# A change to a kernel

A Trainium2 kernel in Tile. Each change is traced through the code before it is run; then its result is given, and at the end why.

## The inputs

From the reference program:

~~~python
D_MODEL = 1024
BATCH = 1
SEQ = 256
DEPTH = 1
HEAD_DIM = 64
A_GROUPS = ((128, 1), (512, 4), (2048, 16))
A_HEADS_PER_GROUP = 2
A_HEADS = A_HEADS_PER_GROUP * len(A_GROUPS)
B_HEADS = 6
B_KV_HEADS = 2
B_GROUP = B_HEADS // B_KV_HEADS
C_HEADS = 4
N_HEADS = A_HEADS + B_HEADS + C_HEADS
MIX_WIDTH = N_HEADS * HEAD_DIM
NSA_CMP_BLOCK = 32
NSA_CMP_STRIDE = 16
NSA_CMP_HIDDEN = 256
NSA_SLC_BLOCK = 64
NSA_SLC_TOPK = 16
NSA_WINDOW = 512
MOBA_BLOCK = 256
MOBA_TOPK = 3
REL_BUCKETS = 32
REL_MAX_DIST = 128
D_FF = 2816
CONV_WIDTH = 3
BAND_BLOCK = 128
SEL_Q_CHUNK = 32
RMS_EPS = 1e-6
NEG_INF = -1e30
FORCE_BONUS = 1e4
ATTN_SCALE = HEAD_DIM ** -0.5
IN_SPLITS = ((A_HEADS * HEAD_DIM,) * 3 + (B_HEADS * HEAD_DIM,) + (B_KV_HEADS * HEAD_DIM,) * 6
             + (B_HEADS * 3,) + (C_HEADS * HEAD_DIM,) * 3 + (3 * D_MODEL,))
IN_COLS = sum(IN_SPLITS)
kernel_name = 'hybrid_dilated_nsa_moba_convffn'
_drawn_inputs = setup_inputs
def setup_inputs(seed: int = 0) -> dict:
    key = jax.random.key(seed)
    k = jax.random.split(key, 18)
    def nrm(kk, shape, scale):
        return jax.random.normal(kk, shape, jnp.float32) * scale
    two_ff = 2 * D_FF
    cmp_in = NSA_CMP_BLOCK * HEAD_DIM
    return {
        'x': nrm(k[0], (BATCH, SEQ, D_MODEL), 1.0),
        'rel_bias': nrm(k[1], (REL_BUCKETS, N_HEADS), 0.3),
        'norm_mix': 1.0 + nrm(k[2], (DEPTH, D_MODEL), 0.01),
        'w_in': nrm(k[3], (DEPTH, D_MODEL, IN_COLS), D_MODEL ** -0.5),
        'cmp_pe_k': nrm(k[4], (DEPTH, NSA_CMP_BLOCK, HEAD_DIM), 0.1),
        'cmp_w1_k': nrm(k[5], (DEPTH, cmp_in, NSA_CMP_HIDDEN), cmp_in ** -0.5),
        'cmp_w2_k': nrm(k[6], (DEPTH, NSA_CMP_HIDDEN, HEAD_DIM), NSA_CMP_HIDDEN ** -0.5),
        'cmp_pe_v': nrm(k[7], (DEPTH, NSA_CMP_BLOCK, HEAD_DIM), 0.1),
        'cmp_w1_v': nrm(k[8], (DEPTH, cmp_in, NSA_CMP_HIDDEN), cmp_in ** -0.5),
        'cmp_w2_v': nrm(k[9], (DEPTH, NSA_CMP_HIDDEN, HEAD_DIM), NSA_CMP_HIDDEN ** -0.5),
        'w_branch': nrm(k[10], (DEPTH, MIX_WIDTH, D_MODEL), MIX_WIDTH ** -0.5),
        'w_out': nrm(k[11], (DEPTH, D_MODEL, D_MODEL), D_MODEL ** -0.5),
        'norm_ffn': 1.0 + nrm(k[12], (DEPTH, D_MODEL), 0.01),
        'w_up': nrm(k[13], (DEPTH, D_MODEL, two_ff), D_MODEL ** -0.5),
        'conv_w': nrm(k[14], (DEPTH, CONV_WIDTH, two_ff), CONV_WIDTH ** -0.5),
        'conv_b': nrm(k[15], (DEPTH, two_ff), 0.01),
        'w_down': nrm(k[16], (DEPTH, D_FF, D_MODEL), D_FF ** -0.5),
        'norm_final': 1.0 + nrm(k[17], (D_MODEL,), 0.01),
    }
def setup_inputs(seed=0):
    import zlib
    import numpy as np
    out = dict(_drawn_inputs(seed))
    spreads = {}
    factors = {'norm_mix': 8.0,
     'cmp_pe_k': 8.0,
     'cmp_pe_v': 5.042,
     'norm_ffn': 7.846,
     'conv_b': 7.759,
     'norm_final': 5.739}
    for name, (base, spread) in spreads.items():
        noise = np.random.default_rng([zlib.crc32(name.encode()), seed]).standard_normal(out[name].shape)
        drawn = base * np.exp(spread * noise) if base else spread * noise
        out[name] = jnp.asarray(drawn.astype(out[name].dtype))
    for name, factor in factors.items():
        out[name] = (out[name] * factor).astype(out[name].dtype)
    return out
~~~

## The kernel

This version passes the check below.

~~~python
import math
from contextlib import ExitStack
import numpy as np
import concourse.bass as bass
import concourse.tile as tile
from concourse import mybir
from concourse._compat import with_exitstack
F32 = mybir.dt.float32
F32R = mybir.dt.float32r
AF = mybir.ActivationFunctionType
ALU = mybir.AluOpType
AX = mybir.AxisListType
P = 128
WARM = 6
S = 256
D = 1024
KC = D // P
DFF = 2816
NFF = DFF // P
NEG = -1e30
EPS = 1e-6
NT = S // P
C_AQ, C_AK, C_AV = 0, 384, 768
C_BQ, C_BKC, C_BVC, C_BKS, C_BVS, C_BKW, C_BVW, C_BG = 1152, 1536, 1664, 1792, 1920, 2048, 2176, 2304
C_CQ, C_CK, C_CV, C_MG = 2322, 2578, 2834, 3090
A_ID, A_GM, A_N = 0, 128, 136
B_SEL, B_MK, B_PE, B_CONV, B_W2, B_N = 0, 96, 160, 192, 368, 624
R_RB, R_OH, R_MK, R_N = 0, 16, 400, 784
def _constants():
    p = np.arange(P)
    sel = np.zeros((P, 96), np.float32)
    sel[p, np.where(p < 64, p % 32, 32 + p % 32 // 16 * 32 + p % 16)] = 1.0
    mk = np.zeros((P, 64), np.float32)
    for t in range(NT):
        pos = t * P + p
        for b in range(16):
            ok = (b < 15) & (b * 16 + 31 <= pos)
            mk[:, t * 32 + b] = np.where(ok, 0.0, NEG)
            mk[:, t * 32 + 16 + b] = ok
    dist = np.arange(384) - 127
    n = np.maximum(dist, 0)
    nf = np.maximum(n, 1).astype(np.float32)
    large = 16 + (np.log(nf / np.float32(16)) / np.float32(math.log(8.0)) * np.float32(16)).astype(np.int32)
    bucket = np.where(n < 16, n, np.minimum(large, 31))
    onehot = (bucket[None, :] == np.arange(32)[:, None]).astype(np.float32)
    mask = np.zeros((32, 384), np.float32)
    for h in range(16):
        ok = dist >= 0
        if h < 2:
            ok = ok & (dist <= 128)
        elif h < 4:
            ok = ok & (dist % 4 == 0)
        elif h < 6:
            ok = ok & (dist % 16 == 0)
        mask[h] = np.where(ok, 0.0, NEG)
    return np.eye(P, dtype=np.float32), sel, mk, onehot, mask
def _unit_list():
    rows = [(0, D)]
    out = [(f"a{i}", "w_in", rows, [(C_AQ + 256 * i, 256)]) for i in range(3)]
    out.append(("kvc", "w_in", rows, [(C_BKC, 256)]))
    out += [(f"v1{i}", "w_in", [(512 * i, 512)], [(C_AV, 384), (C_BVS, 128)]) for i in range(2)]
    heads = [(C_BQ + 64 * h, 64) for h in (0, 3, 1, 4, 2, 5)]
    out.append(("b0", "w_in", rows, heads[:4]))
    out.append(("b1", "w_in", rows, heads[4:] + [(C_BKS, 128)]))
    out += [(f"v2{i}", "w_in", [(512 * i, 512)], [(C_BVW, 146), (C_CV, 256)]) for i in range(2)]
    out.append(("b2", "w_in", rows, [(C_BKW, 128)]))
    out += [(f"c{i}", "w_in", rows, [(C_CQ + 256 * i, 256)]) for i in range(2)]
    mixed = [(0, 384)] + [(384 + 64 * h, 64) for h in (0, 3, 1, 4, 2, 5)] + [(768, 256)]
    for i in range(4):
        out += [(f"g{i}{b}", "w_in", rows, [(C_MG + D * b + 256 * i, 256)]) for b in range(3)]
        out.append((f"br{i}", "w_branch", mixed, [(256 * i, 256)]))
        out.append((f"wo{i}", "w_out", [(256 * i, 256)], [(0, D)]))
    for i in range(NFF // 2):
        out.append((f"fa{i}", "w_up", rows, [(256 * i, 256)]))
        out.append((f"fu{i}", "w_up", rows, [(DFF + 256 * i, 256)]))
        out.append((f"fd{i}", "w_down", [(256 * i, 256)], [(0, D)]))
    return out
def _unit_places():
    at, places = 0, {}
    for name, _, rows, cols in _unit_list():
        k, n = sum(r for _, r in rows) // P, sum(c for _, c in cols)
        places[name] = (at, k, n)
        at += P * k * n
    return places, at
def _laid_out(a):
    places, size = _unit_places()
    wts = np.empty(size, np.float32)
    for name, src, rows, cols in _unit_list():
        at, k, n = places[name]
        w = a[src][0]
        w = np.concatenate([w[r:r + m] for r, m in rows], 0) if len(rows) > 1 else w[rows[0][0]:sum(rows[0])]
        w = np.concatenate([w[:, c:c + m] for c, m in cols], 1)
        wts[at:at + P * k * n] = w.reshape(k, P, n).transpose(1, 0, 2).ravel()
    w1 = np.stack([a["cmp_w1_k"][0].reshape(8, 2, P, 256), a["cmp_w1_v"][0].reshape(8, 2, P, 256)], 1)
    w1 = w1.reshape(8, 4, P, 256).transpose(0, 2, 1, 3)
    eye, sel, mk, onehot, mask = _constants()
    turn = lambda v: v.reshape(-1, P).T
    conv = np.concatenate([a["conv_w"][0], a["conv_b"]], 0)
    w2 = np.stack([a["cmp_w2_k"][0], a["cmp_w2_v"][0]]).reshape(2, 2, P, 64).transpose(2, 0, 1, 3).reshape(P, 256)
    small_a = np.concatenate([eye, turn(a["norm_mix"])], 1)
    small_b = np.concatenate([sel, mk, turn(a["cmp_pe_k"]), turn(a["cmp_pe_v"]),
                              turn(conv), w2], 1)
    table = np.concatenate([a["rel_bias"], onehot, mask], 1)
    return dict(x=a["x"][0], small_a=small_a, small_b=small_b, table=table, w1=w1, wts=wts,
                norms=np.stack([a["norm_ffn"][0], a["norm_final"]]))
@with_exitstack
def decoder_layer(ctx: ExitStack, tc, x, small_a, small_b, table, w1, wts, norms, out):
    nc = tc.nc
    out = out[0]
    places, _ = _unit_places()
    const = ctx.enter_context(tc.tile_pool(name="const", bufs=1))
    act_pool = ctx.enter_context(tc.tile_pool(name="acts", bufs=1))
    wpool = ctx.enter_context(tc.tile_pool(name="wts", bufs=1))
    small = ctx.enter_context(tc.tile_pool(name="small", bufs=4))
    dram = ctx.enter_context(tc.tile_pool(name="dram", bufs=1, space=bass.MemoryType.DRAM))
    psg = ctx.enter_context(tc.tile_pool(name="psg", bufs=2, space=bass.MemoryType.PSUM))
    half = const.tile([P, 1], F32, name="half")
    nc.vector.memset(half, -0.5)
    warm = const.tile([P, 1], F32, name="warm")
    nc.scalar.activation(warm, half, AF.Exp)
    xs = act_pool.tile([P, NT, D], F32, name="xs")
    sa_ = const.tile([P, A_N], F32, name="small_a")
    nc.sync.dma_start(xs[:, 0, :], x[0:P, :])
    nc.sync.dma_start(sa_, small_a)
    nc.sync.dma_start(xs[:, 1, :], x[P:S, :])
    ident, g_mix = sa_[:, A_ID:A_ID + P], sa_[:, A_GM:A_GM + KC]
    UW = 2048
    wpools = [(wpool, 4, 2)]
    turns = [0, 0]
    def next_tile(dtype, name, which):
        names = [w for w in wpools for _ in range(w[which])]
        pool = names[turns[which - 1] % len(names)]
        return pool[0].tile([P, UW], dtype, name=name, bufs=pool[which])
    def raw_tile():
        t = next_tile(F32, "raw", 1)
        turns[0] += 1
        return t
    def square_mean(src, junk, tag):
        ss = small.tile([P, 1], F32, name="ss" + tag)
        nc.scalar.activation(junk, src, AF.Square, scale=D ** -0.5, accum_out=ss)
        return ss
    def rstd_of(sums, tag):
        ms = small.tile([P, 1], F32, name="ms" + tag)
        if len(sums) == 1:
            nc.vector.tensor_scalar_add(ms, sums[0], EPS)
        else:
            nc.vector.tensor_scalar(ms, sums[0], sums[1], EPS, op0=ALU.add, op1=ALU.add)
        r = small.tile([P, 1], F32, name="rs" + tag)
        nc.gpsimd.tensor_tensor(r, ms, half, op=ALU.pow)
        return r
    K_ORDER = [0, 4, 1, 5, 2, 6, 3, 7]
    def turned_norm(t, src, r, g, hi, lo, pools, xn, engines):
        Q = D // 4
        for q, eng in enumerate(engines):
            sl = slice(q * Q, (q + 1) * Q)
            if eng == "v":
                nc.vector.tensor_scalar_mul(xn[:, sl], src[:, sl], r)
            else:
                nc.scalar.activation(xn[:, sl], src[:, sl], AF.Copy, scale=r)
        ps = [p.tile([P, 512], F32, name=n) for p, n in pools]
        for j in range(KC):
            c = K_ORDER[j]
            o = ps[j % len(ps)][:, j // len(ps) * P:(j // len(ps) + 1) * P]
            nc.tensor.transpose(o, xn[:, c * P:(c + 1) * P], ident)
            sl = slice(t * P, (t + 1) * P)
            nc.scalar.activation(hi[:, c, sl], o, AF.Copy, scale=g[:, c:c + 1])
            nc.vector.scalar_tensor_tensor(lo[:, c, sl], o, g[:, c:c + 1], hi[:, c, sl].bitcast(F32),
                                           op0=ALU.mult, op1=ALU.subtract)
    def normed_tiles():
        return [act_pool.tile([P, KC, S], F32R, name="hn_" + w) for w in ("hi", "lo")]
    class Unit:
        def __init__(self, name, cuts=1):
            at, k, n = places[name]
            self.size = k * n
            self.raw = raw_tile()
            self.parts = next_tile(F32R, "whi", 2), next_tile(F32R, "wlo", 2)
            turns[1] += 1
            src = wts[at:at + P * k * n].rearrange("(p n) -> p n", p=P)
            for i in range(cuts):
                sl = slice(k * n * i // cuts, k * n * (i + 1) // cuts)
                nc.sync.dma_start(self.raw[:, sl], src[:, sl])
            self.views = [t[:, :k * n].rearrange("p (k n) -> p k n", k=k) for t in self.parts]
        def hi(self, i, steps):
            sl = slice(self.size * i // steps, self.size * (i + 1) // steps)
            nc.scalar.activation(self.parts[0][:, sl], self.raw[:, sl], AF.Copy)
        def lo(self, i, steps, eng=None):
            sl = slice(self.size * i // steps, self.size * (i + 1) // steps)
            (eng or nc.vector).tensor_sub(self.parts[1][:, sl], self.raw[:, sl], self.parts[0][:, sl].bitcast(F32))
        def split(self, steps, eng):
            for i in range(steps):
                self.hi(i, steps)
                self.lo(i, steps, eng)
            return self.views
    def unit(name, steps=2, eng=None):
        return Unit(name).split(steps, eng)
    def mm3(ps, ah, al, bh, bl, start, stop):
        nc.tensor.matmul(ps, al, bh, start=start, stop=False)
        nc.tensor.matmul(ps, ah, bl, start=False, stop=False)
        nc.tensor.matmul(ps, ah, bh, start=False, stop=stop)
    mix = ctx.enter_context(tc.tile_pool(name="mix", bufs=1))
    o_hi = mix.tile([P, KC, S], F32R, name="o_hi")
    o_lo = mix.tile([P, KC, S], F32R, name="o_lo")
    mixer = ctx.enter_context(ExitStack())
    qkv = mixer.enter_context(tc.tile_pool(name="qkv", bufs=1))
    att = mixer.enter_context(tc.tile_pool(name="att", bufs=1))
    ps_s = mixer.enter_context(tc.tile_pool(name="ps_s", bufs=2, space=bass.MemoryType.PSUM))
    ps_t = mixer.enter_context(tc.tile_pool(name="ps_t", bufs=2, space=bass.MemoryType.PSUM))
    ps_o = mixer.enter_context(tc.tile_pool(name="ps_o", bufs=2, space=bass.MemoryType.PSUM))
    idle = att.tile([P, 384], F32, name="tt", bufs=3)[:, :S]
    nc.gpsimd.memset(idle, 0.0)
    pt = psg.tile([P, 512], F32, name="g")
    for i in range(WARM):
        nc.tensor.matmul(pt[:, :S], idle[:, :P], idle, start=True, stop=True)
    h_hi, h_lo = normed_tiles()
    xn = [act_pool.tile([P, D], F32, name=f"xn{t}") for t in range(NT)]
    ps8 = [p.tile([P, 512], F32, name=n)[:, :S] for _ in range(2)
           for p, n in ((psg, "g"), (ps_s, "s"), (ps_t, "t"), (ps_o, "o"))]
    u_a0 = Unit("a0", cuts=2)
    with tc.manual_schedule(engines={mybir.EngineType.Activation, mybir.EngineType.DVE, mybir.EngineType.Pool}):
        for t in range(NT):
            r = rstd_of([square_mean(xs[:, t, :], xn[t], f"m{t}")], f"m{t}")
            for i in range(2):
                sl = slice(i * 512, (i + 1) * 512)
                nc.vector.tensor_scalar_mul(xn[t][:, sl], xs[:, t, sl], r)
            for c in range(KC):
                nc.tensor.transpose(ps8[c][:, t * P:(t + 1) * P], xn[t][:, c * P:(c + 1) * P], ident)
        u_a0.hi(0, 2)
        nc.vector.tensor_copy(u_a0.parts[0][:, 1024:2048], u_a0.raw[:, 1024:2048])
        for c in range(KC):
            nc.scalar.activation(h_hi[:, c, :], ps8[c], AF.Copy, scale=g_mix[:, c:c + 1])
        for i in range(2):
            u_a0.lo(i, 2, nc.gpsimd)
        for c in range(KC):
            nc.vector.scalar_tensor_tensor(h_lo[:, c, :], ps8[c], g_mix[:, c:c + 1], h_hi[:, c, :].bitcast(F32),
                                           op0=ALU.mult, op1=ALU.subtract)
    def chunk_T(view, pool=psg):
        ps = pool.tile([P, 512], F32, name="g")[:, :S]
        for i, k in enumerate(K_ORDER):
            mm3(ps, view(0, k), view(1, k), h_hi[:, k, :], h_lo[:, k, :], i == 0, i == KC - 1)
        return ps
    def chunks_hi_first(views, pss):
        for a, b in ((0, h_hi), (0, h_lo), (1, h_hi)):
            for view, ps in zip(views, pss):
                for k in range(KC):
                    nc.tensor.matmul(ps, view(a, k), b[:, k, :], start=(a == 0 and b is h_hi and k == 0),
                                     stop=(a == 1 and k == KC - 1))
    def to_sbuf(ps, name, scale=1.0):
        o = qkv.tile([P, S], F32, name=name)
        nc.scalar.activation(o, ps, AF.Copy, scale=scale)
        return o
    def plain(u, c):
        return lambda part, k: u[part][:, k, c * P:(c + 1) * P]
    def proj_V(unit_name, n, name):
        v = qkv.tile([P, NT, n], F32, name=name)
        pss = [psg.tile([P, 512], F32, name="g") for _ in range(NT)]
        for i in range(2):
            u = unit(f"{unit_name}{i}")
            for t in range(NT):
                for k in range(4):
                    kk = 4 * i + k
                    mm3(pss[t][:, :n], h_hi[:, kk, t * P:(t + 1) * P], h_lo[:, kk, t * P:(t + 1) * P],
                        u[0][:, k, :], u[1][:, k, :], kk == 0, kk == KC - 1)
        for t in range(NT):
            nc.vector.tensor_copy(v[:, t, :], pss[t][:, :n])
        return v
    aT = []
    for i in range(3):
        if i == 0:
            u = u_a0.views
            pss = [p.tile([P, 512], F32, name=n)[:, :S] for p, n in ((psg, "g"), (ps_s, "s"))]
            chunks_hi_first([plain(u, c) for c in range(2)], pss)
        else:
            u = unit(f"a{i}")
            pss = [chunk_T(plain(u, c)) for c in range(2)]
        for c in range(2):
            j = 2 * i + c
            aT.append(to_sbuf(pss[c], f"aT{j}", 0.125 if j < 3 else 1.0))
    T = qkv.tile([P, 16, 256], F32, name="T")
    def spare():
        return att.tile([P, 384], F32, name="tt", bufs=3)
    tb = mix.tile([P, 4, S], F32, name="gl", bufs=4).rearrange("p a b -> p (a b)")[:32, :R_N]
    nc.sync.dma_start(tb, table)
    sb_ = const.tile([P, B_N], F32, name="small_b")
    nc.sync.dma_start(sb_, small_b)
    sel = sb_[:, B_SEL:B_SEL + 96]
    pe = [sb_[:, B_PE + 16 * w:B_PE + 16 * w + 16] for w in range(2)]
    vec_c = sb_[:, B_CONV:B_CONV + 176].rearrange("p (w c) -> p w c", w=4)
    w2 = sb_[:, B_W2:B_W2 + 256].rearrange("p (w c d) -> p w c d", w=2, c=2)
    pt = psg.tile([P, 512], F32, name="g")
    nc.tensor.matmul(pt[:16, :384], tb[:, R_RB:R_RB + 16], tb[:, R_OH:R_OH + 384], start=True, stop=True)
    dm = spare()[:16, :]
    nc.vector.tensor_add(dm, pt[:16, :384], tb[:16, R_MK:R_MK + 384])
    tvd = dram.tile([16, 384], F32, name="tvd")
    nc.gpsimd.dma_start(tvd, dm)
    base = tvd[:, :]
    for h0, h1 in ((0, 6), (6, 16)):
        nc.gpsimd.dma_start(T[:, h0:h1, :], bass.AP(tensor=base.tensor, offset=base.offset + 384 * h0,
                                                  ap=[[1, P], [384, h1 - h0], [1, 256]]))
    def bias(h, j0, j1):
        b = T[:, h, 255 - j0:256 - j0]
        return bass.AP(tensor=b.tensor, offset=b.offset, ap=[list(b.ap[0]), [-1, j1 - j0]])
    u = unit("kvc")
    flat = att.tile([P, 2, 16, 32], F32, name="flat")
    nc.vector.memset(flat, 0.0)
    for w in range(2):
        ps = chunk_T(plain(u, w))
        for kv in range(2):
            for odd in range(2):
                rows = slice(64 * odd, 64 * odd + 64)
                src = ps[64 * kv:64 * kv + 64, odd:odd + 1]
                src = bass.AP(tensor=src.tensor, offset=src.offset, ap=[list(src.ap[0]), [2, 16], [16, 15]])
                nc.vector.tensor_add(flat[rows, w, :, kv * 16:kv * 16 + 15], src,
                                     pe[w][rows, :, None].to_broadcast([64, 16, 15]))
    V1 = proj_V("v1", 512, "V1")
    def scores(q, k):
        pss = [ps_s.tile([P, 512], F32, name="s")[:, :384] for _ in range(2)]
        for q0, k1, o in ((0, P, slice(0, 128)), (P, S, slice(128, 384))):
            for i in range(2):
                rows = slice(64 * i, 64 * i + 64)
                nc.tensor.matmul(pss[i][:, o], q[rows, q0:q0 + P], k[rows, 0:k1], start=True, stop=True)
        return pss
    def add_max(dst, ps, bias, m):
        nc.vector.tensor_tensor_reduce(dst, ps, bias, op0=ALU.add, op1=ALU.max, scale=1.0,
                                       scalar=-3e38, accum_out=m)
    def transposed(blocks):
        ps = ps_t.tile([P, 512], F32, name="t")[:, :384]
        for i, b in enumerate(blocks):
            nc.tensor.transpose(ps[:, i * P:(i + 1) * P], b, ident)
        o = att.tile([P, 384], F32, name="pT", bufs=6)
        nc.scalar.activation(o, ps, AF.Copy)
        return o
    def o_tile():
        return ps_o.tile([P, 512], F32, name="o")[:, :S]
    def pv(po, terms, more=()):
        steps = []
        for pT, v, v0 in terms:
            steps.append([(slice(0, S), v[:, 0, v0[h]:v0[h] + 64], pT[h][:, 0:256]) for h in range(2)])
            steps.append([(slice(P, S), v[:, 1, v0[h]:v0[h] + 64], pT[h][:, 256:384]) for h in range(2)])
        steps += [[(slice(0, S), *m[h]) for h in range(2)] for m in more]
        with tc.manual_schedule(engines={mybir.EngineType.PE}):
            for i, step in enumerate(steps):
                for h in (1, 0):
                    cols, a, b = step[h]
                    nc.tensor.matmul(po[64 * h:64 * h + 64, cols], a, b, start=i == 0, stop=i == len(steps) - 1)
    def put_o(po, c):
        nc.scalar.activation(o_hi[:, c, :], po, AF.Copy)
        nc.vector.tensor_sub(o_lo[:, c, :], po, o_hi[:, c, :].bitcast(F32))
    def softmax(ps, h, gate=None):
        t = spare()
        m = small.tile([P, 2], F32, name="m")
        z = small.tile([P, 2], F32, name="z")
        nm = small.tile([P, 2], F32, name="nm")
        for i, (a, b) in enumerate(((0, 128), (128, 384))):
            add_max(t[:, a:b], ps[:, a:b], bias(h, 0 if i else 128, 256), m[:, i:i + 1])
        nc.vector.tensor_scalar_mul(nm, m, -1.0)
        for i, (a, b) in enumerate(((0, 128), (128, 384))):
            nc.scalar.activation(t[:, a:b], t[:, a:b], AF.Exp, bias=nm[:, i:i + 1],
                                 accum_out=z[:, i:i + 1])
        r = small.tile([P, 2], F32, name="r")
        if gate is not None:
            nc.vector.tensor_mul(z, z, gate)
        nc.vector.reciprocal(r, z)
        for i, (a, b) in enumerate(((0, 128), (128, 384))):
            nc.vector.tensor_scalar_mul(t[:, a:b], t[:, a:b], r[:, i:i + 1])
        return transposed([t[:, 0:128], t[:, 128:256], t[:, 256:384]])
    a_pT = {}
    t0 = [att.tile([P, 3, 128], F32, name="t0", bufs=2) for _ in range(2)]
    t1 = [att.tile([P, 3, 256], F32, name="t1", bufs=2) for _ in range(2)]
    m = [small.tile([P, 6], F32, name="m6") for _ in range(2)]
    for g in range(3):
        for hh, ps in enumerate(scores(aT[g], aT[3 + g])):
            add_max(t0[hh][:, g, :], ps[:, 0:128], bias(2 * g + hh, 128, 256), m[hh][:, g:g + 1])
            add_max(t1[hh][:, g, :], ps[:, 128:384], bias(2 * g + hh, 0, 256), m[hh][:, 3 + g:4 + g])
    for hh in range(2):
        nm = small.tile([P, 2], F32, name="nm")
        z = small.tile([P, 2], F32, name="z")
        r = small.tile([P, 2], F32, name="r")
        nc.vector.tensor_reduce(nm, m[hh].rearrange("p (a b) -> p a b", a=2), axis=AX.X, op=ALU.max)
        nc.vector.tensor_scalar_mul(nm, nm, -1.0)
        for i, tt in enumerate((t0[hh], t1[hh])):
            f = tt.rearrange("p a b -> p (a b)")
            nc.scalar.activation(f, f, AF.Exp, bias=nm[:, i:i + 1], accum_out=z[:, i:i + 1])
        nc.vector.reciprocal(r, z)
        for i, tt in enumerate((t0[hh], t1[hh])):
            f = tt.rearrange("p a b -> p (a b)")
            nc.vector.tensor_scalar_mul(f, f, r[:, i:i + 1])
        for g in range(3):
            a_pT[g, hh] = transposed([t0[hh][:, g, :], t1[hh][:, g, 0:128], t1[hh][:, g, 128:256]])
    for g in range(3):
        po = o_tile()
        pv(po, [([a_pT[g, hh] for hh in range(2)], V1, [(2 * g + hh) * 64 for hh in range(2)])])
        put_o(po, g)
    ph = o_tile()
    def hidden(i):
        wt = mix.tile([P, 4, S], F32, name="gl", bufs=4)
        nc.sync.dma_start(wt, w1[i])
        for grp in range(4):
            nc.tensor.matmul(ph[32 * grp:32 * grp + 32, :], flat[:, grp // 2, 2 * i + grp % 2, :], wt[:, grp, :],
                             start=(i == 0), stop=(i == 7))
    for i in range(4):
        hidden(i)
    u = unit("b0")
    bq = [to_sbuf(chunk_T(plain(u, c)), f"bq{c}", 0.125) for c in range(2)]
    for i in range(4, 8):
        hidden(i)
    u = unit("b1")
    bq.append(to_sbuf(chunk_T(plain(u, 0)), "bq2", 0.125))
    bks = to_sbuf(chunk_T(plain(u, 1)), "bks")
    hid = spare()[:, :256]
    nc.vector.tensor_copy(hid, ph)
    pg = ps_t.tile([P, 512], F32, name="t")
    for c in range(2):
        nc.tensor.matmul(pg[:, c * 96:c * 96 + 96], hid[:, c * P:(c + 1) * P], sel, start=True, stop=True)
    gx = att.tile([P, 192], F32, name="gx")
    nc.vector.tensor_copy(gx, pg[:, :192])
    ga = att.tile([P, 192], F32, name="ga")
    nc.vector.tensor_mul(ga, gx, gx)
    nc.vector.tensor_mul(ga, ga, gx)
    nc.vector.scalar_tensor_tensor(ga, ga, 0.044715, gx, op0=ALU.mult, op1=ALU.add)
    nc.scalar.activation(ga, ga, AF.Tanh, scale=math.sqrt(2.0 / math.pi))
    nc.vector.tensor_scalar_mul(gx, gx, 0.5)
    ge = att.tile([P, 2, 96], F32, name="ge")
    nc.vector.scalar_tensor_tensor(ge.rearrange("p a b -> p (a b)"), ga, 1.0, gx, op0=ALU.add, op1=ALU.mult)
    pk = ps_t.tile([P, 512], F32, name="t")
    for c in range(2):
        nc.tensor.matmul(pk[0:64, 0:32], w2[:, 0, c, :], ge[:, c, 0:32], start=(c == 0), stop=(c == 1))
    kcmp = att.tile([P, 32], F32, name="kcmp")
    nc.vector.memset(kcmp, 0.0)
    for kv in range(2):
        nc.vector.tensor_copy(kcmp[64 * kv:64 * kv + 64, kv * 16:kv * 16 + 16], pk[0:64, kv * 16:kv * 16 + 16])
    pk = ps_t.tile([P, 512], F32, name="t")
    for c in range(2):
        nc.tensor.matmul(pk[0:64, 0:64], ge[:, c, 32:96], w2[:, 1, c, :], start=(c == 0), stop=(c == 1))
    vcmp = att.tile([P, 3, 128], F32, name="vcmp")
    nc.gpsimd.memset(vcmp, 0.0)
    for i in range(3):
        for kv in range(2):
            nc.vector.tensor_copy(vcmp[32 * i:32 * i + 16, i, kv * 64:kv * 64 + 64], pk[32 * kv:32 * kv + 16, 0:64])
    V2 = proj_V("v2", 402, "V2")
    u = unit("b2")
    bkw = to_sbuf(chunk_T(plain(u, 0)), "bkw")
    ge1 = att.tile([P, NT, 18], F32, name="ge1")
    nc.scalar.activation(ge1, V2[:, :, 128:146], AF.Exp, scale=-1.0)
    nc.vector.tensor_scalar_add(ge1, ge1, 1.0)
    gsel = ge1.rearrange("p t (h b) -> p t h b", h=6)
    pcT = att.tile([96, 2, S], F32, name="pcT")
    for t in range(NT):
        ps = ps_s.tile([P, 512], F32, name="s")[:, :96]
        for c in range(3):
            nc.tensor.matmul(ps[:, 32 * c:32 * c + 32], bq[c][:, t * P:(t + 1) * P], kcmp, start=True, stop=True)
        ps = ps.rearrange("p (c kv b) -> p kv c b", c=3, kv=2)
        wide = att.tile([P, 6, 32], F32, name="sc", bufs=2)
        nc.vector.memset(wide, 0.0)
        sc = wide[:, :, 0:16]
        mk = sb_[:, B_MK + 32 * t:B_MK + 16 + 32 * t][:, None, :].to_broadcast([P, 3, 16])
        ok = sb_[:, B_MK + 16 + 32 * t:B_MK + 32 + 32 * t][:, None, :].to_broadcast([P, 6, 16])
        for kv in range(2):
            nc.vector.tensor_add(sc[:, 3 * kv:3 * kv + 3, :], ps[:, kv], mk)
        m = small.tile([P, 6], F32, name="m6")
        nc.vector.tensor_reduce(m, sc[:, :, 0:15], axis=AX.X, op=ALU.max)
        nc.vector.tensor_sub(sc, sc, m[:, :, None].to_broadcast([P, 6, 16]))
        nc.scalar.activation(sc, sc, AF.Exp)
        z = small.tile([P, 6], F32, name="z6")
        nc.vector.tensor_reduce(z, sc[:, :, 0:15], axis=AX.X, op=ALU.add)
        nc.vector.tensor_mul(z, z, gsel[:, t, :, 0])
        nc.vector.reciprocal(z, z)
        nc.vector.tensor_mul(sc, sc, ok)
        nc.vector.tensor_mul(sc, sc, z[:, :, None].to_broadcast([P, 6, 16]))
        pp = ps_t.tile([P, 512], F32, name="t")[:96, :S].rearrange("p (a q) -> p a q", a=2)
        for a in range(2):
            nc.tensor.transpose(pp[:, a, :], wide[:, 3 * a:3 * a + 3, :].rearrange("p h b -> p (h b)"), ident)
        nc.vector.tensor_copy(pcT[:, :, t * P:(t + 1) * P], pp)
    for c in range(3):
        po = o_tile()
        pT = {}
        for w, k in ((1, bks), (2, bkw)):
            for kv, ps in enumerate(scores(bq[c], k)):
                h = c + 3 * kv
                pT[w, kv] = softmax(ps, 6 + h, gsel[:, :, h, w])
        pv(po, [([pT[2, kv] for kv in range(2)], V2, [kv * 64 for kv in range(2)]),
                ([pT[1, kv] for kv in range(2)], V1, [384 + kv * 64 for kv in range(2)])],
           [[(vcmp[0:96, c, kv * 64:kv * 64 + 64], pcT[:, kv, :]) for kv in range(2)]])
        put_o(po, 3 + c)
    cT = []
    for i in range(2):
        u = unit(f"c{i}")
        for c in range(2):
            cT.append(to_sbuf(chunk_T(plain(u, c)), f"cT{2 * i + c}", 0.125 if i == 0 else 1.0))
    for j in range(2):
        po = o_tile()
        pT = [softmax(ps, 12 + 2 * j + hh) for hh, ps in enumerate(scores(cT[j], cT[2 + j]))]
        pv(po, [(pT, V2, [146 + (2 * j + hh) * 64 for hh in range(2)])])
        put_o(po, 6 + j)
    def gates(i, pool):
        gl = [pool.tile([P, 4, S], F32, name="gl", bufs=4)[:, 0:3, :] for _ in range(2)]
        for b in range(3):
            u = unit(f"g{i}{b}")
            for c in range(2):
                nc.scalar.activation(gl[c][:, b, :], chunk_T(plain(u, c)), AF.Copy)
        return gl
    gl = {i: gates(i, mix) for i in range(2)}
    mixer.close()
    psg2 = ctx.enter_context(tc.tile_pool(name="psg2", bufs=2, space=bass.MemoryType.PSUM))
    psa = ctx.enter_context(tc.tile_pool(name="psa", bufs=1, space=bass.MemoryType.PSUM))
    pools = [psg, psg2]
    turn = [0]
    def gtile():
        turn[0] ^= 1
        return pools[turn[0]].tile([P, 512], F32, name="g")[:, :S]
    late = ctx.enter_context(tc.tile_pool(name="late", bufs=1))
    def norm_weights(i):
        g = late.tile([P, D], F32, name="g")
        nc.sync.dma_start(g, norms[i:i + 1, :].to_broadcast([P, D]))
        return g
    g_ffn = norm_weights(0)
    wpools.append((ctx.enter_context(tc.tile_pool(name="wts2", bufs=1)), 1, 3))
    merge = ctx.enter_context(ExitStack())
    mpool = merge.enter_context(tc.tile_pool(name="mrg", bufs=2))
    def sums():
        return [[psa.tile([P, 512], F32, name=f"acc{t}{n}") for n in range(2)] for t in range(NT)]
    waiting = []
    def later(acc, ah, al, w, c, start, stop, depth):
        def emit(t, n):
            mm3(acc[t][n], ah[:, t * P:(t + 1) * P], al[:, t * P:(t + 1) * P],
                w[0][:, c, n * 512:(n + 1) * 512], w[1][:, c, n * 512:(n + 1) * 512], start, stop)
        waiting.append(emit)
        while len(waiting) > depth:
            e = waiting.pop(0)
            for t in range(NT):
                for n in range(2):
                    e(t, n)
    def flush(t):
        for n in range(2):
            for e in waiting:
                e(t, n)
        if t == NT - 1:
            waiting.clear()
    branch_k = ((0, 3), (3, 6), (6, 8))
    acc = sums()
    for i in range(4):
        if i not in gl:
            gl[i] = gates(i, mix)
        u = unit(f"br{i}", eng=nc.gpsimd if i == 1 else None)
        uo = unit(f"wo{i}")
        if i == 3:
            first = {name: unit(name) for name in ("fa0",)}
        for c in range(2):
            dc = 2 * i + c
            sg = gl[i][c]
            nc.scalar.activation(sg, sg, AF.Sigmoid)
            mg = mpool.tile([P, S], F32, name="mg")
            tmp = mpool.tile([P, S], F32, name="tmp")
            for b, (k0, k1) in enumerate(branch_k):
                ps = gtile()
                for k in range(k0, k1):
                    mm3(ps, u[0][:, k, c * P:(c + 1) * P], u[1][:, k, c * P:(c + 1) * P],
                        o_hi[:, k, :], o_lo[:, k, :], k == k0, k == k1 - 1)
                if b == 0:
                    nc.vector.tensor_mul(mg, ps, sg[:, b, :])
                else:
                    nc.vector.tensor_mul(tmp, ps, sg[:, b, :])
                    nc.vector.tensor_add(mg, mg, tmp)
            mh = mpool.tile([P, S], F32R, name="mh", bufs=4)
            ml = mpool.tile([P, S], F32R, name="ml", bufs=4)
            nc.scalar.activation(mh, mg, AF.Copy)
            nc.vector.tensor_sub(ml, mg, mh.bitcast(F32))
            later(acc, mh, ml, uo, c, dc == 0, dc == KC - 1, 1 if dc < 6 else 2)
    def add_back(t, junk, tag):
        parts = []
        for n in range(2):
            sl = slice(n * 512, (n + 1) * 512)
            nc.vector.tensor_add(xs[:, t, sl], acc[t][n], xs[:, t, sl])
            parts.append(square_mean(xs[:, t, sl], junk[:, sl], f"{tag}{t}{n}"))
        return rstd_of(parts, f"{tag}{t}")
    h_hi, h_lo = normed_tiles()
    xn = [act_pool.tile([P, D], F32, name=f"xn{t}") for t in range(NT)]
    HALF = [slice(n * 512, (n + 1) * 512) for n in range(2)]
    def add(t, n):
        nc.vector.tensor_add(xs[:, t, HALF[n]], acc[t][n], xs[:, t, HALF[n]])
    def square(t, n):
        return square_mean(xs[:, t, HALF[n]], xn[t][:, HALF[n]], f"f{t}{n}")
    def scale(t, r, n):
        for sl in HALF[n:n + 1]:
            nc.vector.scalar_tensor_tensor(xn[t][:, sl], xs[:, t, sl], r, g_ffn[:, sl], op0=ALU.mult, op1=ALU.mult)
    def turned(t, n):
        pool, name = ((psg, "g"), (psg2, "g"), (psa, "acc00"), (psa, "acc01"))[2 * t + n]
        ps = pool.tile([P, 512], F32, name=name).rearrange("p (c q) -> p c q", c=4)
        for c in range(4):
            nc.tensor.transpose(ps[:, c, :], xn[t][:, (4 * n + c) * P:(4 * n + c + 1) * P], ident)
        return ps
    def turn_hi(t, n, ps):
        nc.scalar.activation(h_hi[:, 4 * n:4 * n + 4, t * P:(t + 1) * P], ps, AF.Copy)
    def turn_lo(t, n, ps):
        hi = h_hi[:, 4 * n:4 * n + 4, t * P:(t + 1) * P]
        nc.vector.tensor_sub(h_lo[:, 4 * n:4 * n + 4, t * P:(t + 1) * P], ps, hi.bitcast(F32))
    fu = dict(first)
    with tc.manual_schedule(engines={mybir.EngineType.Activation, mybir.EngineType.DVE, mybir.EngineType.Pool}):
        flush(0)
        flush(1)
        add(0, 0)
        s00 = square(0, 0)
        add(0, 1)
        s01 = square(0, 1)
        add(1, 0)
        s10 = square(1, 0)
        r = rstd_of([s00, s01], "f0")
        add(1, 1)
        s11 = square(1, 1)
        ps = psa.tile([P, 512], F32, name="acc10")
        for _ in range(4):
            nc.tensor.matmul(ps[:, :P], ident, ident, start=True, stop=True)
        scale(0, r, 0)
        tp = [turned(0, 0)]
        r1 = rstd_of([s10, s11], "f1")
        scale(0, r, 1)
        tp.append(turned(0, 1))
        for n in range(2):
            turn_hi(0, n, tp[n])
        scale(1, r1, 0)
        scale(1, r1, 1)
        tp += [turned(1, n) for n in range(2)]
        for n in range(2):
            turn_lo(0, n, tp[n])
            turn_hi(1, n, tp[2 + n])
        for n in range(2):
            turn_lo(1, n, tp[2 + n])
        for name in ("fu0", "fd0"):
            fu[name] = unit(name)
    merge.close()
    mpool = ctx.enter_context(tc.tile_pool(name="ffn", bufs=2))
    acc = sums()
    def conv(ps, ch):
        y = mpool.tile([P, S], F32, name="cy", bufs=3)
        nc.scalar.activation(y, ps, AF.Identity, bias=vec_c[:, 3, ch:ch + 1], scale=vec_c[:, 2, ch:ch + 1])
        for w, sh in ((1, 1), (0, 2)):
            nc.vector.scalar_tensor_tensor(y[:, sh:], ps[:, :S - sh], vec_c[:, w, ch:ch + 1], y[:, sh:],
                                           op0=ALU.mult, op1=ALU.add)
        return y
    for i in range(NFF // 2):
        ua, uu, ud = (fu.pop(f"f{w}{i}", None) or unit(f"f{w}{i}", 4 if i == 1 and w != "d" else 2) for w in "aud")
        for c in range(2):
            ch = 2 * i + c
            def up(u):
                ps = gtile()
                for k in range(KC):
                    mm3(ps, u[0][:, k, c * P:(c + 1) * P], u[1][:, k, c * P:(c + 1) * P],
                        h_hi[:, k, :], h_lo[:, k, :], k == 0, k == KC - 1)
                return ps
            if ch == 0:
                firsts = [gtile() for _ in range(2)]
                chunks_hi_first([plain(ua, j) for j in range(2)], firsts)
            a = conv(firsts[ch] if ch < 2 else up(ua), ch)
            sa = mpool.tile([P, S], F32, name="sa")
            nc.scalar.activation(sa, a, AF.Silu)
            b = conv(up(uu), NFF + ch)
            nc.vector.tensor_mul(sa, sa, b)
            fh = mpool.tile([P, S], F32R, name="fh", bufs=4)
            fl = mpool.tile([P, S], F32R, name="fl", bufs=4)
            nc.scalar.activation(fh, sa, AF.Copy)
            nc.vector.tensor_sub(fl, sa, fh.bitcast(F32))
            later(acc, fh, fl, ud, c, ch == 0, ch == NFF - 1, 1 if ch < NFF - 3 else 3)
    gfin = norm_weights(1)
    y = raw_tile().rearrange("p (t d) -> p t d", t=NT)
    for t in range(NT):
        flush(t)
        r = add_back(t, y[:, t, :], "z")
        for n in range(2):
            sl = slice(n * 512, (n + 1) * 512)
            nc.vector.tensor_mul(y[:, t, sl], xs[:, t, sl], gfin[:, sl])
        for n in range(2):
            sl = slice(n * 512, (n + 1) * 512)
            if n == 0:
                nc.vector.tensor_scalar_mul(y[:, t, sl], y[:, t, sl], r)
            else:
                nc.scalar.activation(y[:, t, sl], y[:, t, sl], AF.Copy, scale=r)
            nc.sync.dma_start(out[t * P:(t + 1) * P, sl], y[:, t, sl])
_OUTS = [((1, 256, 1024), 'float32')]
def kernel(**inputs):
    import concourse.bacc as _bacc
    from concourse.bass_utils import run_bass_kernel_spmd as _run
    nc = _bacc.Bacc("TRN2", target_bir_lowering=False, num_devices=1)
    given = {n: np.ascontiguousarray(a) for n, a in _laid_out(inputs).items()}
    arrays, args = {}, []
    for name, a in given.items():
        arrays[f"in_{name}_dram"] = a
        args.append(nc.dram_tensor(f"in_{name}_dram", a.shape, mybir.dt.from_np(a.dtype), kind="ExternalInput").ap())
    for i, (shape, dtype) in enumerate(_OUTS):
        dt = mybir.dt.from_np(np.dtype(dtype))
        args.append(nc.dram_tensor(f"out_{i}_dram", shape, dt, kind="ExternalOutput").ap())
    with tile.TileContext(nc) as tc:
        decoder_layer(tc, *args)
    r = _run(nc, [arrays], core_ids=[0])
    got = tuple(r.results[0][f"out_{i}_dram"] for i in range(len(_OUTS)))
    return got[0]
~~~

## The check

Each version is built for the chip and then run in the instruction-level simulator with its race detector on. The run must end, and the outputs must be finite and agree with the reference within bounds. A version can fail by a data race, a semaphore race, a deadlock, NaN or inf, wrong values, a read of memory that it has not written, or a refusal by the build. The simulator fills memory that was never written with NaN and refuses most reads of bytes that still belong to an earlier tile. Tile gives a tile its slot at its first write; tiles of one tag take their slots in the order in which the code first writes them, while other ready work may be reordered; a deadlock over slots is found when the kernel is built.

## Change 1, to the kernel above

~~~diff
--- before.py
+++ after.py
@@ -114,15 +114,15 @@
     small = ctx.enter_context(tc.tile_pool(name="small", bufs=4))
     dram = ctx.enter_context(tc.tile_pool(name="dram", bufs=1, space=bass.MemoryType.DRAM))
     psg = ctx.enter_context(tc.tile_pool(name="psg", bufs=2, space=bass.MemoryType.PSUM))
+    xs = act_pool.tile([P, NT, D], F32, name="xs")
+    sa_ = const.tile([P, A_N], F32, name="small_a")
+    for t in range(NT):
+        nc.sync.dma_start(xs[:, t, :], x[t * P:(t + 1) * P, :])
+    nc.scalar.dma_start(sa_, small_a)
     half = const.tile([P, 1], F32, name="half")
     nc.vector.memset(half, -0.5)
     warm = const.tile([P, 1], F32, name="warm")
     nc.scalar.activation(warm, half, AF.Exp)
-    xs = act_pool.tile([P, NT, D], F32, name="xs")
-    sa_ = const.tile([P, A_N], F32, name="small_a")
-    nc.sync.dma_start(xs[:, 0, :], x[0:P, :])
-    nc.sync.dma_start(sa_, small_a)
-    nc.sync.dma_start(xs[:, 1, :], x[P:S, :])
     ident, g_mix = sa_[:, A_ID:A_ID + P], sa_[:, A_GM:A_GM + KC]
     UW = 2048
     wpools = [(wpool, 4, 2)]
@@ -209,30 +209,61 @@
     idle = att.tile([P, 384], F32, name="tt", bufs=3)[:, :S]
     nc.gpsimd.memset(idle, 0.0)
     pt = psg.tile([P, 512], F32, name="g")
-    for i in range(WARM):
-        nc.tensor.matmul(pt[:, :S], idle[:, :P], idle, start=True, stop=True)
+    def keep_busy(n):
+        for _ in range(n):
+            nc.tensor.matmul(pt[:, :S], idle[:, :P], idle, start=True, stop=True)
     h_hi, h_lo = normed_tiles()
     xn = [act_pool.tile([P, D], F32, name=f"xn{t}") for t in range(NT)]
-    ps8 = [p.tile([P, 512], F32, name=n)[:, :S] for _ in range(2)
-           for p, n in ((psg, "g"), (ps_s, "s"), (ps_t, "t"), (ps_o, "o"))]
+    turned = [p.tile([P, 512], F32, name=n).rearrange("p (c q) -> p c q", c=2)
+              for p, n in ((ps_t, "t"), (ps_t, "t"), (ps_o, "o"), (ps_o, "o"))]
+    xT = [turned[c // 2][:, c % 2, :] for c in range(KC)]
     u_a0 = Unit("a0", cuts=2)
-    with tc.manual_schedule(engines={mybir.EngineType.Activation, mybir.EngineType.DVE, mybir.EngineType.Pool}):
-        for t in range(NT):
-            r = rstd_of([square_mean(xs[:, t, :], xn[t], f"m{t}")], f"m{t}")
-            for i in range(2):
-                sl = slice(i * 512, (i + 1) * 512)
-                nc.vector.tensor_scalar_mul(xn[t][:, sl], xs[:, t, sl], r)
-            for c in range(KC):
-                nc.tensor.transpose(ps8[c][:, t * P:(t + 1) * P], xn[t][:, c * P:(c + 1) * P], ident)
+    HALF = [slice(n * 512, (n + 1) * 512) for n in range(2)]
+    def turn(t):
+        for c in range(KC):
+            nc.tensor.transpose(xT[c][:, t * P:(t + 1) * P], xn[t][:, c * P:(c + 1) * P], ident)
+    with tc.manual_schedule(engines={mybir.EngineType.Activation, mybir.EngineType.DVE, mybir.EngineType.Pool,
+                                     mybir.EngineType.PE}):
+        keep_busy(WARM)
+        r = rstd_of([square_mean(xs[:, 0, :], xn[0], "m0")], "m0")
+        for sl in HALF:
+            nc.vector.tensor_scalar_mul(xn[0][:, sl], xs[:, 0, sl], r)
+        turn(0)
+        keep_busy(2)
+        ss = small.tile([P, 1], F32, name="ssv")
+        nc.vector.tensor_tensor_reduce(xn[1][:, HALF[1]], xs[:, 1, HALF[1]], xs[:, 1, HALF[1]], op0=ALU.mult, op1=ALU.add,
+                                       scale=1.0 / D, scalar=0.0, accum_out=ss)
+        r = rstd_of([square_mean(xs[:, 1, HALF[0]], xn[1][:, HALF[0]], "m1"), ss], "m1")
+        nc.vector.tensor_scalar_mul(xn[1][:, HALF[0]], xs[:, 1, HALF[0]], r)
+        nc.scalar.activation(xn[1][:, HALF[1]], xs[:, 1, HALF[1]], AF.Copy, scale=r)
+        turn(1)
         u_a0.hi(0, 2)
-        nc.vector.tensor_copy(u_a0.parts[0][:, 1024:2048], u_a0.raw[:, 1024:2048])
-        for c in range(KC):
-            nc.scalar.activation(h_hi[:, c, :], ps8[c], AF.Copy, scale=g_mix[:, c:c + 1])
+        keep_busy(1)
+        begun = small.tile([P, 1], F32, name="begun")
+        nc.gpsimd.tensor_copy(begun, xn[1][:, 511:512])
         for i in range(2):
             u_a0.lo(i, 2, nc.gpsimd)
-        for c in range(KC):
-            nc.vector.scalar_tensor_tensor(h_lo[:, c, :], ps8[c], g_mix[:, c:c + 1], h_hi[:, c, :].bitcast(F32),
+        def hi_part(c, eng):
+            if eng == "v":
+                nc.vector.tensor_scalar_mul(h_hi[:, c, :], xT[c], g_mix[:, c:c + 1])
+            else:
+                nc.scalar.activation(h_hi[:, c, :], xT[c], AF.Copy, scale=g_mix[:, c:c + 1])
+        def lo_part(c):
+            nc.vector.scalar_tensor_tensor(h_lo[:, c, :], xT[c], g_mix[:, c:c + 1], h_hi[:, c, :].bitcast(F32),
                                            op0=ALU.mult, op1=ALU.subtract)
+        hi_part(0, "v")
+        hi_part(1, "v")
+        hi_part(2, "a")
+        hi_part(3, "v")
+        hi_part(4, "a")
+        u_a0.hi(1, 2)
+        hi_part(5, "v")
+        lo_part(0)
+        lo_part(1)
+        hi_part(6, "a")
+        hi_part(7, "a")
+        for c in range(2, KC):
+            lo_part(c)
     def chunk_T(view, pool=psg):
         ps = pool.tile([P, 512], F32, name="g")[:, :S]
         for i, k in enumerate(K_ORDER):
@@ -240,8 +271,8 @@
         return ps
     def chunks_hi_first(views, pss):
         for a, b in ((0, h_hi), (0, h_lo), (1, h_hi)):
-            for view, ps in zip(views, pss):
-                for k in range(KC):
+            for k in range(KC):
+                for view, ps in zip(views, pss):
                     nc.tensor.matmul(ps, view(a, k), b[:, k, :], start=(a == 0 and b is h_hi and k == 0),
                                      stop=(a == 1 and k == KC - 1))
     def to_sbuf(ps, name, scale=1.0):
@@ -574,7 +605,6 @@
         return rstd_of(parts, f"{tag}{t}")
     h_hi, h_lo = normed_tiles()
     xn = [act_pool.tile([P, D], F32, name=f"xn{t}") for t in range(NT)]
-    HALF = [slice(n * 512, (n + 1) * 512) for n in range(2)]
     def add(t, n):
         nc.vector.tensor_add(xs[:, t, HALF[n]], acc[t][n], xs[:, t, HALF[n]])
     def square(t, n):
~~~

### Trace

1. The diff, in order.
- Prologue: the `xs` and `small_a` loads move ahead of `half`/`warm`; `sa_` now loads through `nc.scalar.dma_start`.
- Warm-up matmuls become `keep_busy(n)`, writing `pt` (psg, tag "g") from `idle`.
- `ps8`, eight half-bank views over four tags, becomes four full-bank tiles `turned` (two "t", two "o") with views `xT[c]`.
- The manual block gains PE. Token tile 1's sum of squares is split between VectorE (`ssv`) and ScalarE. One half of `xn[1]` is scaled on ScalarE.
- The `tensor_copy` into `u_a0.parts[0][:, 1024:2048]` is removed. A `begun` copy on GpSimd is added, and `u_a0.hi(1, 2)` appears after the `lo` loop.
- The `h_hi` writes split between VectorE and ScalarE through `hi_part`; `lo_part` makes `h_lo`.
- `chunks_hi_first` swaps its two inner loops. `HALF` moves earlier.

2. Loads. `xs[:, t, :]` takes `x[0:128]` and `x[128:256]`, the same bytes as before. `sa_` is 136 columns, filled by one DMA from the ACT queue, which is a legal issuer for a plain copy. `ident` and `g_mix` are slices of it, and Tile makes their readers wait. This closes.

3. Warm-up. Does `pt` get rebound before a `keep_busy` call? The later `pt = psg.tile(...)` for the bias table follows all three calls, so the closure sees the first tile. `idle` is zeroed by `nc.gpsimd.memset(idle, 0.0)` before the first matmul. Each matmul has `start=True` and 256 fp32 columns, within one bank. The results are unread.

4. PSUM tiles for the transposes. Each `turned` tile is [128, 512] fp32, one 2 KiB bank, viewed as `c=2` by 256. For c = 0, `xT[0]` is columns 0 to 255 of the first tile; c = 1 takes columns 256 to 511 of it; c = 7 takes the upper half of the fourth tile. `turn(0)` writes query columns 0:128 of each and `turn(1)` columns 128:256. Does a transpose into one half damage the other? The Trainium skill's PSUM page says a start flag clears bits over the bank, not data, and nothing accumulates here. All 512 columns are written before any `hi_part`, which follows `turn(1)` in program order. `ps_t` and `ps_o` have two buffers each, so four tiles fit. VectorE and ScalarE reads of one bank, such as `hi_part(2, "a")` and `hi_part(3, "v")`, are kept apart by Tile's same-bank serialization.

5. Statistics for t = 1. ScalarE sums `xs[:, 1, 0:512]` with scale D^-0.5, so squares are divided by 1024. VectorE multiplies elementwise with `scale=1.0 / D` and adds into `ss`. `rstd_of` with two sums adds both and EPS, then GpSimd raises to `half`, which is -0.5. The two junk outputs go to disjoint halves of `xn[1]` and are overwritten by the scaled values afterwards. The value is the same mean square as before.

6. Weight split of a0. `Unit("a0", cuts=2)` has k = 8, n = 256, so `size` = 2048; `raw` is filled by two DMAs of 1024 columns. `whi` and `wlo` are fresh tiles, the first of their tags, so nothing earlier has occupied those slots in the tag.
- `u_a0.hi(0, 2)`: ScalarE writes `parts[0][:, 0:1024]`.
- The old code next wrote `parts[0][:, 1024:2048]` by `nc.vector.tensor_copy`; that line is removed.
- `for i in range(2): u_a0.lo(i, 2, nc.gpsimd)`: trip i = 0 computes `parts[1][:, 0:1024]` from `raw` and `parts[0][:, 0:1024]`, which are written.
- Trip i = 1 computes `parts[1][:, 1024:2048]` from `raw[:, 1024:2048]` and `parts[0][:, 1024:2048]`.

7. Who writes `parts[0][:, 1024:2048]` before trip i = 1? The only writer is `u_a0.hi(1, 2)`, printed later, after `hi_part(4, "a")`. Could Tile move it ahead of the read? Dependencies are tracked from the order in which instructions are traced: the `lo` read comes first, so the later `hi` is a write after a read and must wait for it. In addition, ACT and Pool are held to program order by the manual block. The ordering therefore enforces the wrong sense: GpSimd reads those 1024 columns first and ScalarE fills them after.

8. Could the slot hold usable bytes? `whi` for a0 is the first tile allocated in that tag, and its first write is `hi(0, 2)`, which covers only columns 0 to 1023. The remaining 4 KiB per partition are never written at the time of the read, so they hold the simulator's NaN fill. The read covers all 128 partitions of those columns. `wlo`'s second half would become raw minus NaN, and `chunks_hi_first` with `a == 1` uses it for k = 4 to 7, so a NaN would continue into `aT`.

9. Is there a hang before that? Pool runs memset, two `pow` ops, `begun`, `lo(0)`, `lo(1)`. `begun` reads `xn[1][:, 511:512]`, written by VectorE's scaling of `HALF[0]`. `lo(0)` needs `hi(0, 2)`, earlier on ScalarE. `lo(1)` needs only its `raw` DMA, and `hi(1, 2)` waits on `lo(1)`. There is no cycle, so the run reaches the bad read.

10. `h_hi` and `h_lo`. `hi_part` covers c = 0 to 7 exactly once: 0, 1, 3, 5 on VectorE and 2, 4, 6, 7 on ScalarE. `lo_part` covers 0, 1, then 2 to 7, each after its `hi`. A VectorE multiply from one PSUM tensor to SBUF is legal.

11. Loop swap. Two accumulators in separate banks are interleaved; each gets its start at k = 0 of the first pass and its stop at k = 7 of the last. The start of one does not clear the other's bank. The `turn` and `turned` names rebound later are used only after their last old use; `xT` is already a list.

12. Forecast. The certain fault on every schedule is `u_a0.lo(1, 2, nc.gpsimd)` reading `parts[0][:, 1024:2048]` before any write. NaN further on would be its consequence, and the read itself is met first.

Verdict before the run: it reads memory that it has not written, or goes out of bounds (chance of passing: 3 in 100).

### Result

The version read memory that it had not written, or went out of bounds.

~~~text
RuntimeError: Attempt to read data for sbuf tensor whi_113 (id: 18) accessed memory that's uninitialized
~~~

## Trying a fix

Steps 6 to 8 found this fault: the message's `whi_113` is a0's `parts[0]`, of which columns 1024:2048 are unwritten when `u_a0.lo(1, 2, nc.gpsimd)` reads them. The repair must put only that subtraction behind `u_a0.hi(1, 2)`, keeping the chosen ScalarE order.

~~~diff
--- before.py
+++ after.py
@@ -242,6 +242,5 @@
         begun = small.tile([P, 1], F32, name="begun")
         nc.gpsimd.tensor_copy(begun, xn[1][:, 511:512])
-        for i in range(2):
-            u_a0.lo(i, 2, nc.gpsimd)
+        u_a0.lo(0, 2, nc.gpsimd)
         def hi_part(c, eng):
             if eng == "v":
@@ -258,4 +257,5 @@
         hi_part(4, "a")
         u_a0.hi(1, 2)
+        u_a0.lo(1, 2, nc.gpsimd)
         hi_part(5, "v")
         lo_part(0)
~~~

Each half of `parts[0]` is now written before its subtraction, so both 1024-column reads are initialized. Pool's second subtraction waits for ScalarE, whose earlier work never waits for that subtraction, so no cycle appears. No tile or byte is added. The remaining risk is a second fault hidden behind the early stop, in the split statistics, the PSUM views or the swapped matmul loops; steps 4, 5, 10 and 11 hold. Chance of passing: 91 in 100.

The patched version passed the check.

The run confirms that the read of unwritten bytes is gone, and the check found no second fault behind it; the patched version was not run on a chip. The patch cures the fault and keeps every part of the change. It gives up Pool's second subtraction running ahead of `hi_part(2, "a")` and `hi_part(4, "a")` on ScalarE. Tracing `u_a0.hi(1, 2)` before the old loop would be another place to mend.

## Why change 1 failed

The deciding rule comes from the code and the language's dependency tracking: a read depends only on writes traced before it, so a writer traced later becomes a write after a read and waits for it. In the passing kernel the second trip of the `lo` loop was protected by the `nc.vector.tensor_copy` printed before it.

A chip would be harmed (not run): `wlo` columns 1024 to 2047 would hold raw minus leftover bytes, while `whi` later gets the right value, so in `chunks_hi_first` the weights for k = 4 to 7 would be wrong.

The trace in hindsight. The right cause was reached. Step 7 decided it, by naming `u_a0.hi(1, 2)` as the only writer of the second half and showing that tracing order makes it wait for the read; step 6 gave the removed `tensor_copy`.

The message settles that the read met bytes of a `whi` tile that had not been written (step 8) and that the run reached the read (step 9). The pass of the patched version bears out steps 4, 5, 10 and 11 as far as the check reaches. The NaN carried into `aT` was not run, since the read was refused first.

To carry over. When a change deletes the instruction that filled part of a tile and a replacement appears elsewhere, check for each column range that the new writer is traced before its first reader, since under Tile a later write only waits for the read.
